# Two-layer modulated mixer step with Fourier, pooling, attention and convolution branches

A Trainium2 kernel in Tile, and a series of changes to it. Each change is traced through the code, then its result is given.

The kernel runs two layers over 384 tokens, 128 of prompt and 256 of sample, kept with channels on the partitions. Each layer forms normalised `hh` and `hl` tiles, multiplies them by streamed weights split into `hi` and `lo` parts, and feeds four gated branches whose results meet in `w_out`. Modulation for later use is computed meanwhile: `pump` takes items from a `pe` list, which use PE matmuls, and from a `dve` list, which accumulate on the Vector engine in `macc` tiles. Tiles come from pools with fixed slots per tag, and data dependences and slot releases order the engines. The early loads are also kept in the order of the code, until `in_order.close()`.

## The inputs

The reference program's inputs, by name, type and shape:

~~~text
x_prompt: float32 [1, 128, 2048]
x_sample: float32 [1, 256, 2048]
cache_k: float32 [1, 2, 4, 128, 128]
cache_v: float32 [1, 2, 4, 128, 128]
c: float32 [1, 2048]
c_ctx: float32 [2048]
norm_g: float32 [2, 2048]
w_mod: float32 [2, 2048, 6144]
b_mod: float32 [2, 6144]
w_in: float32 [2, 2048, 5632]
w_fourier: float32 [2, 512, 512]
w_pool: float32 [2, 4, 128, 128]
pool_scale: float32 [2, 512]
diff_lambda: float32 [2, 4, 64]
subln_g: float32 [2, 128]
conv_dw: float32 [2, 31, 512]
conv_dw_b: float32 [2, 512]
conv_ln_g: float32 [2, 512]
conv_ln_b: float32 [2, 512]
w_conv_pw: float32 [2, 512, 512]
w_out: float32 [2, 2048, 2048]
final_g: float32 [2048]
~~~

## The kernel

This version passes the check below.

~~~python
import math
from contextlib import ExitStack
import concourse.bass as bass
import concourse.tile as tile
from concourse import mybir
from concourse._compat import with_exitstack
F32 = mybir.dt.float32
F32R = mybir.dt.float32r
AF = mybir.ActivationFunctionType
ALU = mybir.AluOpType
AX = mybir.AxisListType
P = 128
D = 2048
SEQ = 128
DEC = 256
NT = SEQ + DEC
DEPTH = 2
KC = D // P
BR = 512
NIN = 11 * BR
GRID_W = 64
EPS = 1e-6
WINDOWS = (2, 4, 8, 16)
CONV_W = 31
TB = NT // P
F_X, F_G, P_X, P_G, Q_, K_, V_, A_G, C_A, C_B, C_G = range(11)
Y_F, Y_P, Y_A, Y_C = range(4)
VEC_EARLY = [("c_ctx", KC), ("c", KC), ("norm_g", DEPTH * KC), ("b_mod", DEPTH * 3 * KC)]
VEC_LATE = [("final_g", KC), ("dw_b", 8), ("ln_g", 8), ("ln_b", 8), ("pscale", 8), ("subln", DEPTH),
            ("dw", DEPTH * CONV_W * 4)]
CONST_PARTS = VEC_EARLY + [
    ("ident", 128),
] + VEC_LATE + [
    ("cdft", 256),
    ("dft_p", 256),
    ("dft_e", 256),
    ("dft_o", 256),
    ("cos", 256),
    ("sin", 256),
    ("edge", 64),
]
CONST_OFF = {}
_o = 0
for _n, _w in CONST_PARTS:
    CONST_OFF[_n] = (_o, _w)
    _o += _w
CONST_COLS = _o
@with_exitstack
def mixer_step(
    ctx: ExitStack,
    tc: tile.TileContext,
    x_in, cache_k, cache_v, consts, lam, packs,
    y_prompt, y_sample, new_k, new_v,
):
    nc = tc.nc
    PRIO = 1000
    PE0, PE1, DV0, DV1 = 78, 45, 61, 34
    NS, NG = 3, 1
    WF, WP, WQ, WC = 3, 2, 3, 0
    YC1, YC2, YC3, YT = 1, 4, 1, 2
    NB1, NB2 = 2, 2
    YA = 5
    BP = 2
    one = ctx.enter_context(tc.tile_pool(name="one", bufs=1))
    big = {n: ctx.enter_context(tc.tile_pool(name="p" + n, bufs=k))
           for n, k in (("H", 8), ("X", 4), ("M", 4), ("Y", 5))}
    cvp = ctx.enter_context(tc.tile_pool(name="cvp", bufs=1))
    pbp = ctx.enter_context(tc.tile_pool(name="pbp", bufs=4))
    cap = ctx.enter_context(tc.tile_pool(name="cap", bufs=1))
    rawp = ctx.enter_context(tc.tile_pool(name="rawp", bufs=5))
    hip = ctx.enter_context(tc.tile_pool(name="hip", bufs=3))
    lop = ctx.enter_context(tc.tile_pool(name="lop", bufs=3))
    kvp = ctx.enter_context(tc.tile_pool(name="kvp", bufs=2))
    tiny = ctx.enter_context(tc.tile_pool(name="tiny", bufs=2))
    tmpp = ctx.enter_context(tc.tile_pool(name="tmpp", bufs=2))
    mmp = ctx.enter_context(tc.tile_pool(name="mmp", bufs=4, space=bass.MemoryType.PSUM))
    smp = ctx.enter_context(tc.tile_pool(name="smp", bufs=3, space=bass.MemoryType.PSUM))
    mdp = ctx.enter_context(tc.tile_pool(name="mdp", bufs=1, space=bass.MemoryType.PSUM))
    drp = ctx.enter_context(tc.tile_pool(name="drp", bufs=1, space=bass.MemoryType.DRAM))
    uid = [0]
    def nm(s):
        uid[0] += 1
        return f"{s}_{uid[0]}"
    def gtile(pool, s, shape=(P, 4, NT), dt=F32):
        return big[pool].tile(list(shape), dt, tag=pool, name=nm(s))
    def cvtile(s):
        return cvp.tile([P, 4, 432], F32, tag="cv", name=nm(s))
    def sm(s, shape=(P, 512)):
        return smp.tile(list(shape), F32, tag="sm", name=nm(s))
    def tt(out, a, b, op, eng=None):
        (eng or nc.vector).tensor_tensor(out=out, in0=a, in1=b, op=op)
    def stt(out, a, s, b, op0, op1):
        nc.vector.scalar_tensor_tensor(out=out, in0=a, scalar=s, in1=b, op0=op0, op1=op1)
    def act(out, a, func, **kw):
        nc.scalar.activation(out=out, in_=a, func=func, **kw)
    def copy_a(out, a, scale=1.0):
        nc.scalar.activation(out=out, in_=a, func=AF.Copy, scale=scale)
    cst = one.tile([P, CONST_COLS], F32, tag="cst", name="cst")
    def cview(n):
        o, w = CONST_OFF[n]
        return cst[:, o:o + w]
    ident = cview("ident")
    cdft = cview("cdft")
    dft_p = cview("dft_p")
    dft_e = cview("dft_e")
    dft_o = cview("dft_o")
    cos_t = cview("cos")
    sin_t = cview("sin")
    edge = cview("edge").rearrange("p (g e) -> p g e", g=4)
    ones = one.tile([P, P], F32, tag="ones", name="ones")
    nc.vector.memset(ones, 1.0)
    eps_t = one.tile([P, 1], F32, tag="eps", name="eps_t")
    nc.vector.memset(eps_t, EPS)
    cmod = one.tile([P, KC, 32], F32, tag="cmod", name="cmod")
    nc.vector.memset(cmod, 0.0)
    pick = one.tile([P, 2, 32], F32, tag="pick", name="pick")
    nc.vector.memset(pick, 0.0)
    for v in range(2):
        nc.vector.memset(pick[:, v, v:v + 1], 1.0)
    in_order = ExitStack()
    in_order.enter_context(tc.manual_schedule(engines={mybir.EngineType.SP}))
    o1 = CONST_OFF["ident"][0] + P
    nc.sync.dma_start(out=cst[:, :o1], in_=consts[:, :o1])
    xT = []
    for g in range(4):
        xT.append(gtile("X", "xT"))
        nc.sync.dma_start(out=xT[g], in_=x_in[g])
    act(cmod[:, :, 0], cview("c_ctx"), AF.Silu)
    act(cmod[:, :, 1], cview("c"), AF.Silu)
    warm = one.tile([P, 1], F32, tag="warm", name="warm")
    act(warm, cmod[:, 0, 2:3], AF.Sqrt, bias=eps_t[:, 0:1])
    ncol = cview("norm_g")
    bcol = cview("b_mod")
    xd = [drp.tile([P, 4, NT], F32, tag=f"xd{g}", name=f"xd{g}") for g in range(4)]
    ssq = sm("ssq")
    for g in range(4):
        xsq = gtile("M", "xsq0")
        for b in range(4):
            act(xsq[:, b, :], xT[g][:, b, :], AF.Square)
            for t in range(TB):
                nc.tensor.matmul(ssq[:, t:t + 1], lhsT=xsq[:, b, t * P:(t + 1) * P], rhs=ones[:, 0:1],
                                 start=g == 0 and b == 0 and t == 0, stop=g == 3 and b == 3 and t == TB - 1)
    dwc = cview("dw").rearrange("p (l t b) -> p l t b", l=DEPTH, b=4)
    def late_vectors():
        nc.sync.dma_start(out=cst[:, o1:], in_=consts[:, o1:])
        nc.vector.tensor_scalar(out=cview("dw"), in0=cview("dw"), scalar1=0.5, scalar2=None, op0=ALU.mult)
    def col(n, i, k=1):
        return cview(n)[:, i:i + k]
    nlam = one.tile([P, DEPTH], F32, tag="nlam", name="nlam")
    lam_init = [0.8 - 0.6 * math.exp(-0.3 * l) for l in range(DEPTH)]
    def make_lambda():
        lbc = kvp.tile([P, DEPTH * 4 * 64], F32, tag="kv", name="lbc")
        nc.sync.dma_start(out=lbc, in_=lam)
        lv = lbc.rearrange("p (l f d) -> p l f d", l=DEPTH, f=4)
        lprod = gtile("X", "lprod", (P, DEPTH, 2, 64))
        for l in range(DEPTH):
            tt(lprod[:, l], lv[:, l, 0::2, :], lv[:, l, 1::2, :], ALU.mult)
        lsum = tiny.tile([P, DEPTH, 2], F32, tag="lsum", name="lsum")
        nc.vector.tensor_reduce(out=lsum, in_=lprod, axis=AX.X, op=ALU.add)
        lexp = tiny.tile([P, DEPTH, 2], F32, tag="lexp", name="lexp")
        act(lexp, lsum, AF.Exp)
        for l in range(DEPTH):
            stt(nlam[:, l:l + 1], lexp[:, l, 1:2], -lam_init[l], lexp[:, l, 0:1], ALU.add, ALU.subtract)
    prio = [None]
    def ahead():
        return tc.high_priority(offset=PRIO if prio[0] else 0)
    def wtile(src, nk=None, shape=(P, 2, 512)):
        nk = nk or shape[1]
        n = shape[2]
        w = nk * n
        raw = rawp.tile(list(shape), F32, tag="raw", name=nm("raw"))
        hi = hip.tile([P, 1024], F32R, tag="hi", name=nm("hi"))
        lo = lop.tile([P, 1024], F32R, tag="lo", name=nm("lo"))
        r = raw.rearrange("p a b -> p (a b)")[:, :w]
        with ahead():
            nc.sync.dma_start(out=raw[:, :nk], in_=src)
            copy_a(hi[:, :w], r)
            tt(lo[:, :w], r, hi[:, :w].bitcast(F32), ALU.subtract)
        def part(t):
            def at(j, cs=slice(0, n)):
                return t[:, j * n + cs.start:j * n + cs.stop]
            return at
        return part(hi), part(lo)
    def w_src(name, l, k0, c0, nk=2, n=512):
        def rows(a):
            return a[l, k0 * P:(k0 + nk) * P, c0:c0 + n].reshape(nk, P, n).transpose(1, 0, 2)
        return packs[name].take(rows, (P, nk, n))
    AB = [one.tile([P, KC, 2, 2], F32, tag=f"AB{l}", name=f"AB{l}") for l in range(DEPTH)]
    GT = [one.tile([P, KC, 2], F32, tag=f"GT{l}", name=f"GT{l}") for l in range(DEPTH)]
    mod_ps = {}
    MOD = ("shift", "scale", "gate")
    def mod_items(l, segs, nk):
        return [(l, segs, k0, nk) for k0 in range(0, KC, nk)]
    def mod_item(l, segs, k0, nk):
        nb = sum(n for _, _, n in segs)
        w = nb * P
        if prio[0]:
            raw = rawp.tile([P, nk, nb, P], F32, tag="raw", name=nm("mraw"))
        else:
            raw = gtile("Y", "mraw", (P, nk, nb, P))
        with ahead():
            def rows(a):
                parts = []
                for kind, b0, n in segs:
                    c0 = MOD.index(kind) * D + b0 * P
                    parts.append(a[l, k0 * P:(k0 + nk) * P, c0:c0 + n * P].reshape(nk, P, n, P))
                import numpy as np
                return np.concatenate(parts, axis=2).transpose(1, 0, 2, 3)
            nc.sync.dma_start(out=raw, in_=packs["w_mod"].take(rows, (P, nk, nb, P)))
        key = (l, segs)
        if k0 == 0:
            mod_ps[key] = mdp.tile([P, 512], F32, tag="md", name=nm("mod"))
        ps = mod_ps[key]
        for j in range(nk):
            for q in range(4):
                qs = slice(32 * q, 32 * q + 32)
                nc.tensor.matmul(ps[qs, 0:nb * 32].rearrange("p (b n) -> p b n", n=32), lhsT=cmod[:, k0 + j, :],
                                 rhs=raw[:, j, :, qs], start=(k0 + j == 0), stop=(k0 + j == KC - 1))
        if k0 + nk == KC:
            del mod_ps[key]
            T = one.tile([P, 8, 32], F32, tag="S", name=nm("T"))
            nc.vector.transpose(out=T[:, 0:nb, :].rearrange("p b n -> p (b n)"), in_=ps[:, 0:nb * 32])
            o = 0
            for kind, b0, n in segs:
                mod_store(l, kind, b0, n, T[:, o:o + n, 0:2])
                o += n
    def mod_store(l, kind, b0, n, mp):
        def bc(t, o):
            return t[:, o:o + n].unsqueeze(2).to_broadcast([P, n, 2])
        bias = bc(bcol, (l * 3 + MOD.index(kind)) * KC + b0)
        if kind == "shift":
            tt(AB[l][:, b0:b0 + n, 1, :], mp, bias, ALU.add)
        elif kind == "scale":
            tt(mp, mp, bias, ALU.add)
            stt(AB[l][:, b0:b0 + n, 0, :], mp, 1.0, bc(ncol, l * KC + b0), ALU.add, ALU.mult)
        else:
            tt(GT[l][:, b0:b0 + n, :], mp, bias, ALU.add)
    def mod_group(l, k0, nk):
        return mod_items(l, (("shift", k0, nk), ("scale", k0, nk)), 4 // nk)
    def mod_wide(l, kind, k0):
        return mod_items(l, ((kind, k0, 8),), 1)
    def side_items(l, kind, b0):
        return [(l, kind, b0, k) for k in range(KC)]
    side_acc = {}
    side_pool = ["X"]
    def side_item(l, kind, b0, k):
        pool = side_pool[0]
        key = (l, kind, b0)
        if k == 0:
            side_acc[key] = [gtile(pool, "macc", (P, 1024)) for _ in range(2)]
        acc = side_acc[key]
        raw = gtile(pool, "sraw", (P, 1, 1024))
        c0 = MOD.index(kind) * D + b0 * P
        with ahead():
            nc.sync.dma_start(out=raw, in_=w_src("w_mod", l, k, c0, 1, 1024))
        for v in range(2):
            cv = cmod[:, k, v:v + 1]
            if k == 0:
                nc.vector.tensor_scalar(out=acc[v], in0=raw[:, 0, :], scalar1=cv, scalar2=None, op0=ALU.mult)
            else:
                stt(acc[v], raw[:, 0, :], cv, acc[v], ALU.mult, ALU.add)
        if k + 1 == KC:
            del side_acc[key]
            ps = sm("mds", (P, 8, 32))
            for q in range(4):
                qs = slice(32 * q, 32 * q + 32)
                for v in range(2):
                    nc.tensor.matmul(ps[qs], lhsT=pick[:, v, :], rhs=acc[v].rearrange("p (b n) -> p b n", n=P)[:, :, qs],
                                     start=v == 0, stop=v == 1)
            T = one.tile([P, 8, 32], F32, tag="S", name=nm("T"))
            nc.vector.transpose(out=T.rearrange("p b n -> p (b n)"), in_=ps.rearrange("p b n -> p (b n)"))
            mod_store(l, kind, b0, 8, T[:, :, 0:2])
    fill = {"pe": [], "dve": []}
    rate = {"pe": 0.0, "dve": 0.0}
    due = {"pe": 0.0, "dve": 0.0}
    burst = {"pe": BP, "dve": 1}
    def pump(flush=False):
        step()
        for e, item in (("pe", mod_item), ("dve", side_item)):
            due[e] += rate[e]
            if fill[e] and (due[e] >= burst[e] or flush):
                n = len(fill[e]) if flush else int(due[e])
                for _ in range(min(n, len(fill[e]))):
                    due[e] -= 1.0
                    item(*fill[e].pop(0))
            if not fill[e]:
                due[e] = 0.0
    tasks = []
    def start(gen):
        tasks.append(gen)
        return gen
    def advance(gen):
        try:
            next(gen)
        except StopIteration:
            tasks.remove(gen)
    def finish(*gens):
        for gen in gens:
            while gen in tasks:
                advance(gen)
    def step():
        for gen in list(tasks):
            advance(gen)
    def share(l, units, n_side):
        n_pe = len(units) - n_side
        for kind, b0 in units[:n_pe]:
            fill["pe"].extend(mod_wide(l, kind, b0))
        for kind, b0 in units[n_pe:]:
            fill["dve"].extend(side_items(l, kind, b0))
    def pe_mods(n):
        for _ in range(min(n, len(fill["pe"]))):
            mod_item(*fill["pe"].pop(0))
    def set_rate(e, tiles):
        rate[e] = len(fill[e]) / tiles
    SEG = ((0, SEQ, 0), (SEQ, NT, 1))
    def rstd_cols(src_ap, n, scale):
        s = tiny.tile([P, n], F32, tag=f"sq{n}", name=nm("sq"))
        act(s, src_ap, AF.Sqrt, scale=scale, bias=eps_t[:, 0:1])
        r = tiny.tile([P, n], F32, tag=f"rs{n}", name=nm("rs"))
        nc.vector.reciprocal(out=r, in_=s)
        return r
    def bcast_tokens(r):
        dg = tmpp.tile([P, TB, P], F32, tag="t1", name=nm("dg"))
        for t in range(TB):
            nc.vector.tensor_scalar(out=dg[:, t, :], in0=ident, scalar1=r[:, t:t + 1], scalar2=None, op0=ALU.mult)
        bc = sm("bc")
        nc.tensor.matmul(bc[:, :NT], lhsT=ones, rhs=dg.rearrange("p t k -> p (t k)"))
        return bc
    def token_sums(st, acc, start=True, stop=True):
        for t in range(TB):
            nc.tensor.matmul(st[:, t:t + 1], lhsT=acc[:, t * P:(t + 1) * P], rhs=ones[:, 0:1], start=start and t == 0,
                             stop=stop and t == TB - 1)
        return st[:, 0:TB]
    def make_h(l, xT, bc, kcs, hh, hl):
        for kc in kcs:
            g, b = divmod(kc, 4)
            tmp = tmpp.tile([P, NT], F32, tag="t1", name=nm("ht"))
            for a, z, v in SEG:
                stt(tmp[:, a:z], xT[g][:, b, a:z], AB[l][:, kc, 0, v:v + 1], bc[:, a:z], ALU.mult, ALU.mult)
            for a, z, v in SEG:
                act(hh[g][:, b, a:z], tmp[:, a:z], AF.Identity, bias=AB[l][:, kc, 1, v:v + 1])
            for a, z, v in SEG:
                stt(hl[g][:, b, a:z], tmp[:, a:z], AB[l][:, kc, 1, v:v + 1], hh[g][:, b, a:z].bitcast(F32),
                    ALU.add, ALU.subtract)
    def mm3(ps, wh, wl, ah, al, start, stop):
        nc.tensor.matmul(ps, lhsT=wh, rhs=ah, start=start, stop=False)
        nc.tensor.matmul(ps, lhsT=wh, rhs=al, start=False, stop=False)
        nc.tensor.matmul(ps, lhsT=wl, rhs=ah, start=False, stop=stop)
    def main_tile(ps4, hi, lo, kcs, ah, al, start, stop):
        for j, kc in enumerate(kcs):
            g, kb = divmod(kc, 4)
            for b in range(4):
                cs = slice(b * P, (b + 1) * P)
                mm3(ps4[b][:, :NT], hi(j, cs), lo(j, cs), ah[g][:, kb, :], al[g][:, kb, :],
                    start and j == 0, stop and j == len(kcs) - 1)
    def in_chunk(l, ci, hh, hl):
        ps4 = [mmp.tile([P, 512], F32, tag="mm", name=nm("mm")) for _ in range(4)]
        for kt in range(8):
            hi, lo = wtile(w_src("w_in", l, 2 * kt, ci * BR))
            main_tile(ps4, hi, lo, (2 * kt, 2 * kt + 1), hh, hl, kt == 0, kt == 7)
            pump()
        return ps4
    def v_chunk(l, hh, hl):
        ps3 = [mmp.tile([P, 512], F32, tag="mm", name=nm("mm")) for _ in range(TB)]
        for kt in range(8):
            hi, lo = wtile(w_src("w_in", l, 2 * kt, V_ * BR))
            for j in range(2):
                kc = 2 * kt + j
                g, kb = divmod(kc, 4)
                for t in range(TB):
                    ts = slice(t * P, (t + 1) * P)
                    st = kt == 0 and j == 0
                    sp = kt == 7 and j == 1
                    nc.tensor.matmul(ps3[t], lhsT=hh[g][:, kb, ts], rhs=hi(j), start=st, stop=False)
                    nc.tensor.matmul(ps3[t], lhsT=hh[g][:, kb, ts], rhs=lo(j), start=False, stop=False)
                    nc.tensor.matmul(ps3[t], lhsT=hl[g][:, kb, ts], rhs=hi(j), start=False, stop=sp)
            pump()
        return ps3
    def split(src, nmx):
        hi = gtile("Y", nmx + "h", dt=F32R)
        copy_a(hi, src)
        lo = gtile("Y", nmx + "l", dt=F32R)
        tt(lo, src, hi.bitcast(F32), ALU.subtract)
        return hi, lo
    def small_proj(name, l, src, done, wait):
        for _ in range(wait):
            yield
        ah, al = src
        wt = [wtile(w_src(name, l, 2 * kt, 0)) for kt in range(2)]
        for b in range(4):
            cs = slice(b * P, (b + 1) * P)
            ps = sm("sp")
            for kc in range(4):
                hi, lo = wt[kc // 2]
                mm3(ps[:, :NT], hi(kc % 2, cs), lo(kc % 2, cs), ah[:, kc, :], al[:, kc, :], kc == 0, kc == 3)
            done(b, ps[:, :NT])
    PP0, PS0 = 8, 8 + SEQ + 8
    PEND = PS0 + DEC + 8
    def pbtile(t):
        return pbp.tile([P, PEND], F32, tag="pb", name=nm(t))
    UL = CONV_W // 2
    UP, US = UL, UL + SEQ + UL
    UEND = US + DEC + UL
    def glu_tanh(src, th=None):
        if th is None:
            th = gtile("M", "th")
        for b in range(4):
            act(th[:, b, :], src(b), AF.Tanh, scale=0.5)
        return th
    def glu_u(src, th):
        u = cvtile("u")
        nc.gpsimd.memset(u[:, :, 0:UP], 0.0)
        nc.gpsimd.memset(u[:, :, UP + SEQ:US], 0.0)
        nc.gpsimd.memset(u[:, :, US + DEC:UEND], 0.0)
        for b in range(4):
            s = src(b)
            stt(u[:, b, UP:UP + SEQ], th[:, b, 0:SEQ], 1.0, s[:, 0:SEQ], ALU.add, ALU.mult)
            stt(u[:, b, US:US + DEC], th[:, b, SEQ:NT], 1.0, s[:, SEQ:NT], ALU.add, ALU.mult)
        return u
    def conv(l, u):
        y = u[:, :, 0:NT]
        n = UEND - 2 * UL
        for b in range(4):
            acc = cap.tile([P, UEND - 2 * UL], F32, tag="ca", name=nm("cacc"))
            act(acc[:, 0:n], u[:, b, 0:n], AF.Identity, scale=dwc[:, l, 0, b:b + 1], bias=col("dw_b", l * 4 + b))
            for t in range(1, CONV_W - 1):
                stt(acc[:, 0:n], u[:, b, t:t + n], dwc[:, l, t, b:b + 1], acc[:, 0:n], ALU.mult, ALU.add)
            t = CONV_W - 1
            for a, z, p0 in ((0, SEQ, 0), (SEQ, NT, SEQ + UL)):
                w = z - a
                stt(y[:, b, a:z], u[:, b, t + p0:t + p0 + w], dwc[:, l, t, b:b + 1], acc[:, p0:p0 + w],
                    ALU.mult, ALU.add)
        return y
    def conv_norm(l, y, hi, lo):
        s1 = tmpp.tile([P, NT], F32, tag="t1", name=nm("lsum"))
        nc.vector.tensor_reduce(out=s1, in_=y.rearrange("p b t -> p t b"), axis=AX.X, op=ALU.add)
        for _ in range(YC1):
            yield
        m = sm("mean")
        nc.tensor.matmul(m[:, :NT], lhsT=ones, rhs=s1)
        mb = tmpp.tile([P, NT], F32, tag="t1", name=nm("lmean"))
        copy_a(mb, m[:, :NT], scale=1.0 / BR)
        tt(y, y, mb.unsqueeze(1).to_broadcast([P, 4, NT]), ALU.subtract)
        sq = gtile("M", "csq")
        act(sq, y, AF.Square)
        s2 = tmpp.tile([P, NT], F32, tag="t1", name=nm("lsq"))
        nc.vector.tensor_reduce(out=s2, in_=sq.rearrange("p b t -> p t b"), axis=AX.X, op=ALU.add)
        for _ in range(YC2):
            yield
        r = rstd_cols(token_sums(sm("st"), s2), TB, 1.0 / BR)
        for _ in range(YC3):
            yield
        bc = bcast_tokens(r)
        for b in range(4):
            tt(y[:, b, :], y[:, b, :], bc[:, :NT], ALU.mult)
        for b in range(4):
            act(y[:, b, :], y[:, b, :], AF.Silu, scale=col("ln_g", l * 4 + b), bias=col("ln_b", l * 4 + b))
            copy_a(hi[:, b, :], y[:, b, :])
            tt(lo[:, b, :], y[:, b, :], hi[:, b, :].bitcast(F32), ALU.subtract)
    def rope(x):
        sh = gtile("X", "rsh")
        m1 = gtile("X", "rm")
        n4 = [P, 4, DEC]
        mask = [(i + 16) % 32 for i in range(32)]
        shv = sh[:, :, 0:DEC]
        for b in range(4):
            nc.vector.stream_shuffle(sh[:, b, 0:DEC], x[:, b, SEQ:NT], mask)
        tt(m1[:, :, 0:DEC], x[:, :, SEQ:NT], cos_t.unsqueeze(1).to_broadcast(n4), ALU.mult)
        tt(shv, shv, sin_t.unsqueeze(1).to_broadcast(n4), ALU.mult)
        tt(x[:, :, SEQ:NT], m1[:, :, 0:DEC], shv, ALU.add)
    def keys(l, k, q, kc):
        with ahead():
            nc.sync.dma_start(out=kc, in_=cache_k[l])
        yield
        nc.sync.dma_start(out=new_k[l], in_=k[:, :, 0:SEQ])
        yield
        rope(k)
        yield
        rope(q)
    def attention(l, q, k, kctx, v, cv, mix):
        sums = tiny.tile([P, 12, 2], F32, tag="sums", name=nm("sums"))
        nmx = tiny.tile([P, 12, 2], F32, tag="nmx", name=nm("nmx"))
        ss = tiny.tile([P, 12], F32, tag="ss", name=nm("ss"))
        otok = gtile("M", "otok", (P, TB, 4, P))
        def normalize(dst, p1, p2, i, n):
            r = tiny.tile([P, n, 2], F32, tag=f"r{n}", name=nm("r"))
            nc.vector.reciprocal(out=r, in_=sums[:, i:i + n, :])
            for k in range(n):
                copy_a(p1(k), p1(k), scale=r[:, k, 0:1])
                nc.vector.tensor_scalar(out=r[:, k, 1:2], in0=r[:, k, 1:2], scalar1=nlam[:, l:l + 1], scalar2=None,
                                        op0=ALU.mult)
                stt(dst(k), p2(k), r[:, k, 1:2], p1(k), ALU.mult, ALU.add)
        pp = gtile("X", "pp", (P, 3, 4, P))
        sc = [sm("scp", (P, 4, P)) for _ in range(2)]
        for h in range(4):
            for m in range(2):
                ms = slice(64 * m, 64 * m + 64)
                nc.tensor.matmul(sc[m][:, h, :], lhsT=q[ms, h, 0:SEQ], rhs=k[ms, h, 0:SEQ])
        for m in range(2):
            nc.vector.tensor_reduce(out=nmx[:, 0:4, m], in_=sc[m], axis=AX.X, op=ALU.max)
        nc.vector.tensor_scalar(out=nmx[:, 0:4, :], in0=nmx[:, 0:4, :], scalar1=-0.125, scalar2=None, op0=ALU.mult)
        for h in range(4):
            for m in range(2):
                act(pp[:, m, h, :], sc[m][:, h, :], AF.Exp, scale=0.125, bias=nmx[:, h, m:m + 1],
                    accum_out=sums[:, h, m:m + 1])
        normalize(lambda k: pp[:, 2, k, :], lambda k: pp[:, 0, k, :], lambda k: pp[:, 1, k, :], 0, 4)
        for _ in range(YA):
            yield
        ps = sm("apT", (P, 4, P))
        for h in range(4):
            nc.tensor.transpose(ps[:, h, :], pp[:, 2, h, :], ident)
        nc.scalar.copy(out=pp[:, 0], in_=ps)
        yield
        ps = sm("apo", (P, 4, P))
        for h in range(4):
            nc.tensor.matmul(ps[:, h, :], lhsT=pp[:, 0, h, :], rhs=v[:, 0, h * P:(h + 1) * P])
        for h in range(4):
            act(pp[:, 1, h, :], ps[:, h, :], AF.Square, accum_out=ss[:, h:h + 1])
        nc.scalar.copy(out=otok[:, 0], in_=ps)
        yield
        for h in range(4):
            i = 4 + 2 * h
            pt = gtile("X", "pt", (P, 2, 2, NT))
            scs = {}
            for qb in range(2):
                for m in range(2):
                    scs[qb, m] = sm("scs")
                for cs, kk in ((slice(0, P), kctx[:, h, :]), (slice(P, NT), k[:, h, SEQ:NT])):
                    for m in range(2):
                        ms = slice(64 * m, 64 * m + 64)
                        qs = q[ms, h, SEQ + qb * P:SEQ + (qb + 1) * P]
                        nc.tensor.matmul(scs[qb, m][:, cs], lhsT=qs, rhs=kk[ms])
                for m in range(2):
                    nc.vector.tensor_reduce(out=nmx[:, i + qb, m:m + 1], in_=scs[qb, m][:, :NT], axis=AX.X,
                                            op=ALU.max)
                nc.vector.tensor_scalar(out=nmx[:, i + qb, :], in0=nmx[:, i + qb, :], scalar1=-0.125, scalar2=None,
                                        op0=ALU.mult)
                for m in range(2):
                    act(pt[:, qb, m, :], scs[qb, m][:, :NT], AF.Exp, scale=0.125, bias=nmx[:, i + qb, m:m + 1],
                        accum_out=sums[:, i + qb, m:m + 1])
                yield
            normalize(lambda k: pt[:, k, 0, :], lambda k: pt[:, k, 0, :], lambda k: pt[:, k, 1, :], i, 2)
            for _ in range(YT):
                yield
            aT = gtile("X", "aT", (P, 3, 2, P))
            for qb in range(2):
                ps = sm("asT", (P, 4, P))
                for kb in range(3):
                    nc.tensor.transpose(ps[:, kb, :], pt[:, qb, 0, kb * P:(kb + 1) * P], ident)
                nc.scalar.copy(out=aT[:, :, qb, :], in_=ps[:, 0:3, :])
            yield
            ps = sm("aso", (P, 4, P))
            for qb in range(2):
                for kb in range(3):
                    vv = cv[:, h, :] if kb == 0 else v[:, kb, h * P:(h + 1) * P]
                    nc.tensor.matmul(ps[:, qb, :], lhsT=aT[:, kb, qb, :], rhs=vv, start=(kb == 0), stop=(kb == 2))
            for qb in range(2):
                act(pt[:, qb, 1, 0:P], ps[:, qb, :], AF.Square, accum_out=ss[:, i + qb:i + qb + 1])
            nc.scalar.copy(out=otok[:, 1:3, h, :], in_=ps[:, 0:2, :])
        r = rstd_cols(ss, 12, 1.0 / P)
        for h in range(4):
            copy_a(otok[:, 0, h, :], otok[:, 0, h, :], scale=r[:, h:h + 1])
            for qb in range(2):
                i = 4 + 2 * h + qb
                copy_a(otok[:, 1 + qb, h, :], otok[:, 1 + qb, h, :], scale=r[:, i:i + 1])
        yield
        sg = tiny.tile([P, 1], F32, tag="sg", name=nm("sg"))
        nc.vector.tensor_scalar(out=sg, in0=col("subln", l), scalar1=1.0 - lam_init[l], scalar2=None, op0=ALU.mult)
        for h in range(4):
            ps = sm("oT")
            for t in range(TB):
                nc.tensor.transpose(ps[:, t * P:(t + 1) * P], otok[:, t, h, :], ident)
            copy_a(mix[:, h, :], ps[:, :NT], scale=sg[:, 0:1])
    def fourier(fx, fm):
        def stage_a(t, gh):
            ps = sm("fa", (P, 2, 256))
            for g in range(2):
                nc.tensor.matmul(ps[:, g, :], lhsT=fx[:, 2 * gh + g, t * P:(t + 1) * P], rhs=cdft)
            return ps
        U = []
        for gh in range(2):
            u = gtile("Y", "u", (P, 3, 2, 256))
            U.append(u)
            nc.scalar.copy(out=u[:, 0], in_=stage_a(0, gh))
            nc.scalar.copy(out=u[:, 1], in_=stage_a(1, gh))
            ps = stage_a(2, gh)
            tt(u[:, 2], u[:, 1], ps, ALU.subtract)
            tt(u[:, 1], u[:, 1], ps, ALU.add)
            yield
        fh, fl = (gtile("Y", n, dt=F32R) for n in ("fmh", "fml"))
        fm.extend((fh, fl))
        for g in range(4):
            ps = sm("fb")
            for k, w in enumerate((dft_p, dft_e, dft_o)):
                for i in range(2):
                    cs = slice(i * P, (i + 1) * P)
                    nc.tensor.matmul(ps[:, k * P:(k + 1) * P], lhsT=U[g // 2][:, k, g % 2, cs], rhs=w[:, cs],
                                     start=(i == 0), stop=(i == 1))
            src = ps[:, SEQ:NT].rearrange("p (e m) -> p m e", e=2)
            hs = fh[:, g, SEQ:NT].rearrange("p (m e) -> p m e", e=2)
            ls = fl[:, g, SEQ:NT].rearrange("p (m e) -> p m e", e=2)
            copy_a(fh[:, g, 0:SEQ], ps[:, 0:SEQ])
            copy_a(hs, src)
            tt(fl[:, g, 0:SEQ], ps[:, 0:SEQ], fh[:, g, 0:SEQ].bitcast(F32), ALU.subtract)
            tt(ls, src, hs.bitcast(F32), ALU.subtract)
            if g % 2:
                yield
    def pool_mix(l, px):
        E = PEND
        for g, w in enumerate(WINDOWS):
            x, t1 = pbtile("px"), pbtile("pt1")
            nc.gpsimd.memset(x[:, 0:PP0], 0.0)
            nc.gpsimd.memset(x[:, PP0 + SEQ:PS0], 0.0)
            nc.gpsimd.memset(x[:, PS0 + DEC:PEND], 0.0)
            nc.scalar.copy(out=x[:, PP0:PP0 + SEQ], in_=px[:, g, 0:SEQ])
            nc.scalar.copy(out=x[:, PS0:PS0 + DEC], in_=px[:, g, SEQ:NT])
            tt(t1[:, 1:E], x[:, 0:E - 1], x[:, 1:E], ALU.add)
            t = t1
            if w >= 4:
                t2 = pbtile("pt2")
                tt(t2[:, 2:E - 1], t1[:, 1:E - 2], t1[:, 3:E], ALU.add)
                t = t2
            if w >= 8:
                tt(t1[:, 4:E - 3], t2[:, 2:E - 5], t2[:, 6:E - 1], ALU.add)
                t = t1
            if w >= 16:
                tt(t2[:, 8:E - 7], t1[:, 4:E - 11], t1[:, 12:E - 3], ALU.add)
                t = t2
            for s0, n in ((PP0, SEQ), (PS0, DEC)):
                tt(t[:, s0:s0 + 8], t[:, s0:s0 + 8], edge[:, g, 0:8], ALU.mult)
                tt(t[:, s0 + n - 8:s0 + n], t[:, s0 + n - 8:s0 + n], edge[:, g, 8:16], ALU.mult)
            for a, z, s0 in ((0, SEQ, PP0), (SEQ, NT, PS0)):
                stt(px[:, g, a:z], t[:, s0:s0 + z - a], 1.0 / w, x[:, s0:s0 + z - a], ALU.mult, ALU.subtract)
    def pool_proj(l, px, mix):
        for _ in range(WP):
            yield
        ph, plo = split(px, "pl")
        for _ in range(WQ):
            yield
        hi, lo = wtile(packs["w_pool"].take(lambda a: a[l].transpose(1, 0, 2), (P, 4, P)), shape=(P, 4, P))
        for g in range(4):
            ps = sm("pp")
            mm3(ps[:, :NT], hi(g), lo(g), ph[:, g, :], plo[:, g, :], True, True)
            copy_a(mix[:, g, :], ps[:, :NT], scale=col("pscale", l * 4 + g))
    def gate_mul(ps4, mix, yh, yl, last=False):
        sg = [pbtile("sg") for _ in range(4)]
        for b in range(4):
            act(sg[b][:, :NT], ps4[b][:, :NT], AF.Silu)
        if last:
            act(warm, sg[3][:, 0:1], AF.Square)
            act(warm, warm, AF.Sqrt, bias=eps_t[:, 0:1])
        for b in range(4):
            tt(mix[:, b, :], mix[:, b, :], sg[b][:, :NT], ALU.mult)
            copy_a(yh[:, b, :], mix[:, b, :])
            tt(yl[:, b, :], mix[:, b, :], yh[:, b, :].bitcast(F32), ALU.subtract)
    def evac4(ps4, pool, s):
        t = gtile(pool, s)
        for b in range(4):
            nc.scalar.copy(out=t[:, b, :], in_=ps4[b][:, :NT])
        return t
    stat = ssq[:, 0:TB]
    for l in range(DEPTH):
        bc_ps = bcast_tokens(rstd_cols(stat, TB, 1.0 / D))
        bc = one.tile([P, NT], F32, tag="bs", name=nm("bcs"))
        copy_a(bc, bc_ps[:, :NT])
        hh = [gtile("H", "hh", dt=F32R) for _ in range(4)]
        hl = [gtile("H", "hl", dt=F32R) for _ in range(4)]
        res = {}
        if l == 0:
            lead = (C_B, C_A, K_, Q_)
            groups = [(0, 1), (1, 1)] + [(k, 2) for k in range(2, KC, 2)]
            for it in mod_group(0, *groups[0]):
                mod_item(*it)
            kcs = (0,)
            make_h(0, xT, bc, kcs, hh, hl)
            acc = {}
            for gi, (k0, nk) in enumerate(groups):
                last = gi + 1 == len(groups)
                nxt = mod_wide(0, "gate", 0)[:8] if last else mod_group(0, *groups[gi + 1])
                quota = (1, 1, 2, 0) if len(nxt) == 4 else (2, 2, 4, 0)
                kcs = tuple(range(k0, k0 + nk))
                for ci, nq in zip(lead, quota):
                    ps4 = [mmp.tile([P, 512], F32, tag="mm", name=nm("mm")) for _ in range(4)]
                    hi, lo = wtile(w_src("w_in", 0, k0, ci * BR, nk), nk)
                    for it in nxt[:nq]:
                        mod_item(*it)
                    nxt = nxt[nq:]
                    if nq == 0 and not last:
                        k1, nk1 = groups[gi + 1]
                        make_h(0, xT, bc, range(k1, k1 + nk1), hh, hl)
                    main_tile(ps4, hi, lo, kcs, hh, hl, True, True)
                    if gi == 0:
                        acc[ci] = evac4(ps4, "M", "acc")
                    else:
                        for b in range(4):
                            tt(acc[ci][:, b, :], acc[ci][:, b, :], ps4[b][:, :NT], ALU.add)
                if last:
                    late_vectors()
            prio[0] = True
            in_order.close()
            make_lambda()
            fill["pe"].extend(mod_wide(0, "gate", 0)[8:] + mod_wide(0, "gate", 8))
            share(1, [(kind, b0) for b0 in range(0, KC, 8) for kind in ("shift", "scale")], NS)
            set_rate("pe", PE0)
            src = {ci: (lambda b, ci=ci: acc[ci][:, b, :]) for ci in lead}
            th = glu_tanh(src[C_B], acc[C_B])
            u = glu_u(src[C_A], th)
            k, q = acc[K_], acc[Q_]
        else:
            side_pool[0] = "X"
            set_rate("pe", PE1)
            make_h(l, xT, bc_ps, range(2), hh, hl)
            make_h(l, xT, bc, range(2, KC), hh, hl)
            ps4 = in_chunk(l, C_B, hh, hl)
            th = glu_tanh(lambda b: ps4[b][:, :NT])
            ps4b = in_chunk(l, C_A, hh, hl)
            u = glu_u(lambda b: ps4b[b][:, :NT], th)
            k = evac4(in_chunk(l, K_, hh, hl), "M", "k")
            q = evac4(in_chunk(l, Q_, hh, hl), "M", "q")
        kctx = kvp.tile([P, 4, P], F32, tag="kv", name=nm("kctx"))
        cv = kvp.tile([P, 4, P], F32, tag="kv", name=nm("cv"))
        nc.sync.dma_start(out=cv, in_=cache_v[l])
        kt = start(keys(l, k, q, kctx))
        ps3 = v_chunk(l, hh, hl)
        v = gtile("M", "v", (P, TB, 512))
        for t in range(TB):
            nc.scalar.copy(out=v[:, t, :], in_=ps3[t])
        nc.sync.dma_start(out=new_v[l], in_=v[:, 0, :])
        finish(kt)
        yh, yl = {}, {}
        def gate(ci, yi, mix, *need):
            ps4 = in_chunk(l, ci, hh, hl)
            finish(*need)
            yh[yi] = gtile("M" if yi == Y_C else "Y", "yh", dt=F32R)
            yl[yi] = gtile("M" if yi in (Y_P, Y_C) else "Y", "yl", dt=F32R)
            gate_mul(ps4, mix, yh[yi], yl[yi], yi == Y_C)
        mix_a = gtile("M", "mixa")
        at = start(attention(l, q, k, kctx, v, cv, mix_a))
        fx = evac4(in_chunk(l, F_X, hh, hl), "Y", "fx")
        fm = []
        ft = start(fourier(fx, fm))
        px = evac4(in_chunk(l, P_X, hh, hl), "Y", "px")
        finish(ft)
        pool_mix(l, px)
        gate(A_G, Y_A, mix_a, at)
        mix_f = gtile("M", "mixf")
        mix_p = gtile("M", "mixp")
        ft = start(small_proj("w_fourier", l, fm, lambda b, ps: nc.scalar.copy(out=mix_f[:, b, :], in_=ps), WF))
        pt = start(pool_proj(l, px, mix_p))
        gate(F_G, Y_F, mix_f, ft, pt)
        set_rate("dve", (DV0, DV1)[l])
        y = conv(l, u)
        cs = [gtile("M", n, dt=F32R) for n in ("csh", "csl")]
        ct = start(conv_norm(l, y, *cs))
        gate(P_G, Y_P, mix_p, ct)
        mix_c = gtile("M", "mixc")
        ct = start(small_proj("w_conv_pw", l, cs, lambda b, ps: nc.scalar.copy(out=mix_c[:, b, :], in_=ps), WC))
        gate(C_G, Y_C, mix_c, ct)
        while any(k[0] == l for k in side_acc):
            side_item(*fill["dve"].pop(0))
        side_pool[0] = "H"
        xr = []
        for g in range(4):
            xr.append(gtile("X", "xr"))
            nc.sync.dma_start(out=xr[g], in_=x_in[g] if l == 0 else xd[g])
        xT = xr
        order = [yi * 2 + i for yi in (Y_A, Y_F, Y_P, Y_C) for i in range(2)]
        sacc = one.tile([P, NT], F32, tag="bs", name=nm("sacc"))
        final = l == DEPTH - 1
        tots = []
        def finish_block(g, b, ps, outs):
            kc = 4 * g + b
            x = xT[g][:, b, :]
            for a, z, vv in SEG:
                stt(x[:, a:z], ps[:, a:z], GT[l][:, kc, vv:vv + 1], x[:, a:z], ALU.mult, ALU.add)
            if kc == 0:
                act(sacc, x, AF.Square)
            else:
                sq = tmpp.tile([P, NT], F32, tag="t1", name=nm("xsq"))
                act(sq, x, AF.Square)
                if kc < KC - 1:
                    tt(sacc, sacc, sq, ALU.add)
                else:
                    tots.append(token_sums(tots[0], sq, start=False))
            if final:
                copy_a(x, x, scale=col("final_g", kc))
                for t in range(TB):
                    nc.tensor.transpose(outs[t][:, b * P:(b + 1) * P], x[:, t * P:(t + 1) * P], ident)
        otk = []
        for g in range(4):
            ps4 = [mmp.tile([P, 512], F32, tag="mm", name=nm("mm")) for _ in range(4)]
            if g < 3:
                for i, kt in enumerate(order):
                    hi, lo = wtile(w_src("w_out", l, 2 * kt, g * BR))
                    main_tile(ps4, hi, lo, (2 * kt, 2 * kt + 1), yh, yl, i == 0, i == 7)
                    pump()
            outs = [sm("otp") for _ in range(TB)] if final else None
            for b in range(4):
                if g == 3:
                    c0 = g * BR + b * P
                    for k0 in range(0, KC, 8):
                        hi, lo = wtile(w_src("w_out", l, k0, c0, 8, P), shape=(P, 8, P))
                        for j in range(8):
                            kc = k0 + j
                            mm3(ps4[b][:, :NT], hi(j), lo(j), yh[kc // 4][:, kc % 4, :],
                                yl[kc // 4][:, kc % 4, :], kc == 0, kc == KC - 1)
                        pump()
                        if b == 3 and k0 == 0:
                            tots.append(mdp.tile([P, 512], F32, tag="md", name=nm("st")) if final else sm("st"))
                            token_sums(tots[0], sacc, stop=False)
                finish_block(g, b, ps4[b], outs)
            if not final:
                nc.sync.dma_start(out=xd[g], in_=xT[g])
            elif g < 3:
                ot = gtile("H", "ot", (P, TB, BR))
                for t in range(TB):
                    nc.scalar.copy(out=ot[:, t, :], in_=outs[t])
                otk.append([ot[:, t, :] for t in range(TB)])
            else:
                otk.append(outs)
        pump(flush=True)
        rate["pe"] = rate["dve"] = 0.0
        if not final:
            share(1, [("gate", b0) for b0 in range(0, KC, 8)], NG)
            pe_mods(NB1)
        stat = tots[1]
        if not final:
            pe_mods(NB2)
    r = rstd_cols(stat, TB, 1.0 / D)
    n = 0
    for g in range(4):
        res = gtile("H", "res", (P, TB, BR))
        for t in range(TB):
            if n % 5 in (1, 3):
                copy_a(res[:, t, :], otk[g][t], scale=r[:, t:t + 1])
            else:
                nc.vector.tensor_scalar(out=res[:, t, :], in0=otk[g][t], scalar1=r[:, t:t + 1], scalar2=None,
                                        op0=ALU.mult)
            n += 1
            cs = slice(g * BR, (g + 1) * BR)
            dst = y_prompt[0, :, cs] if t == 0 else y_sample[0, (t - 1) * P:t * P, cs]
            nc.sync.dma_start(out=dst, in_=res[:, t, :])
def shape_constants():
    import numpy as np
    def dft(n, s):
        k = np.arange(n)
        a = 2.0 * np.pi * ((k[:, None] * k[None, :]) % n) / n
        return np.cos(a) / math.sqrt(s), np.sin(a) / math.sqrt(s)
    parts = {"ident": np.eye(P)}
    cc, sc = dft(P, P)
    parts["cdft"] = np.concatenate([cc, -sc], axis=1)
    parts["dft_p"] = np.concatenate(dft(SEQ, SEQ), axis=1)
    cs, ss = dft(DEC, DEC)
    parts["dft_e"] = np.concatenate([cs[0:P, 0::2], ss[0:P, 0::2]], axis=1)
    parts["dft_o"] = np.concatenate([cs[0:P, 1::2], ss[0:P, 1::2]], axis=1)
    nf = 16
    inv = np.float32(10000.0) ** (-np.arange(nf, dtype=np.float32) / np.float32(nf))
    pos = np.arange(DEC)
    t = np.stack([pos // GRID_W, pos % GRID_W]).astype(np.float32)
    cos = np.zeros((P, DEC))
    sin = np.zeros((P, DEC))
    for p in range(P):
        ax, half, f = (p % 64) // 32, (p % 32) // 16, p % 16
        ang = (t[ax] * inv[f]).astype(np.float64)
        cos[p] = np.cos(ang)
        sin[p] = np.sin(ang) * (1.0 if half else -1.0)
    parts["cos"], parts["sin"] = cos, sin
    edge = np.zeros((4, 16))
    for g, w in enumerate(WINDOWS):
        for i in range(8):
            edge[g, i] = w / (min(i + w // 2, SEQ) - max(i - w // 2, 0))
            j = SEQ - 8 + i
            edge[g, 8 + i] = w / (min(j + w // 2, SEQ) - max(j - w // 2, 0))
    parts["edge"] = np.broadcast_to(edge.reshape(1, 64), (P, 64))
    return parts
WEIGHTS = ("w_in", "w_mod", "w_out", "w_fourier", "w_pool", "w_conv_pw")
_OUTS = [((1, SEQ, D), "float32"), ((1, DEC, D), "float32"), ((DEPTH, P, 4, SEQ), "float32"),
         ((DEPTH, SEQ, BR), "float32")]
class Pack:
    def __init__(self, ap, size):
        self.ap, self.size, self.at, self.parts = ap, size, 0, []
    def take(self, rows, shape):
        n = math.prod(shape)
        assert self.at + n <= self.size
        flat = self.ap[self.at:self.at + n]
        self.at += n
        self.parts.append(rows)
        if len(shape) == 3:
            return flat.rearrange("(p a b) -> p a b", p=shape[0], a=shape[1])
        return flat.rearrange("(p a b c) -> p a b c", p=shape[0], a=shape[1], b=shape[2])
    def array(self, a):
        import numpy as np
        assert self.at == self.size
        return np.concatenate([np.ascontiguousarray(rows(a)).ravel() for rows in self.parts])
def channel_columns(i):
    import numpy as np
    def cols(a):
        return np.asarray(a, np.float32).reshape(-1, P).T
    parts = {"c_ctx": cols(i["c_ctx"]), "c": cols(i["c"]), "norm_g": cols(i["norm_g"]), "b_mod": cols(i["b_mod"]),
             "final_g": cols(i["final_g"]), "dw_b": cols(i["conv_dw_b"]), "ln_g": cols(i["conv_ln_g"]),
             "ln_b": cols(i["conv_ln_b"]), "pscale": cols(i["pool_scale"]), "subln": cols(i["subln_g"]),
             "dw": cols(i["conv_dw"])}
    parts.update(shape_constants())
    return np.ascontiguousarray(np.concatenate([parts[n] for n, _ in CONST_PARTS], axis=1).astype(np.float32))
def kernel(**inputs):
    import numpy as _np
    import concourse.bacc as _bacc
    import concourse.tile as _tile
    from concourse import mybir as _mybir
    from concourse.bass_utils import run_bass_kernel_spmd as _run
    i = {n: _np.ascontiguousarray(a) for n, a in inputs.items()}
    nc = _bacc.Bacc("TRN2", target_bir_lowering=False, num_devices=1)
    f32 = _mybir.dt.from_np(_np.dtype("float32"))
    x = _np.concatenate([i["x_prompt"][0], i["x_sample"][0]], axis=0)
    arrays = {
        "in_x_dram": x.T.reshape(4, 4, P, NT).transpose(0, 2, 1, 3),
        "in_cache_k_dram": i["cache_k"][0].transpose(0, 3, 1, 2),
        "in_cache_v_dram": i["cache_v"][0].transpose(0, 2, 1, 3),
        "in_consts_dram": channel_columns(i),
        "in_lambda_dram": _np.broadcast_to(i["diff_lambda"].reshape(1, -1), (P, i["diff_lambda"].size)),
    }
    arrays = {n: _np.ascontiguousarray(a) for n, a in arrays.items()}
    args = [nc.dram_tensor(n, a.shape, f32, kind="ExternalInput").ap() for n, a in arrays.items()]
    packs = {}
    for n in WEIGHTS:
        size = i[n].size
        packs[n] = Pack(nc.dram_tensor(f"in_{n}_dram", (size,), f32, kind="ExternalInput").ap(), size)
    args.append(packs)
    for k, (shape, dtype) in enumerate(_OUTS):
        dt = _mybir.dt.from_np(_np.dtype(dtype))
        args.append(nc.dram_tensor(f"out_{k}_dram", shape, dt, kind="ExternalOutput").ap())
    with _tile.TileContext(nc) as tc:
        mixer_step(tc, *args)
    for n in WEIGHTS:
        arrays[f"in_{n}_dram"] = packs[n].array(i[n])
    r = _run(nc, [arrays], core_ids=[0])
    y_prompt, y_sample, nk, nv = (r.results[0][f"out_{k}_dram"] for k in range(len(_OUTS)))
    new_k = _np.ascontiguousarray(nk.transpose(0, 2, 3, 1))[None]
    new_v = _np.ascontiguousarray(nv.reshape(DEPTH, SEQ, 4, P).transpose(0, 2, 1, 3))[None]
    return y_prompt, y_sample, new_k, new_v
~~~

## The check

Each version is built for the chip and then run in the instruction-level simulator with its race detector on. The run must end, and the outputs must be finite and agree with the reference within bounds. A version can fail by a data race (a PSUM bank conflict among them), a semaphore race, a deadlock, NaN or inf, wrong values, a read of memory that it has not written, or a refusal by the build. The simulator fills memory that was never written with NaN and refuses most reads of bytes that still belong to an earlier tile. Tile gives a tile its slot at its first write; tiles of one tag take their slots in the order in which the code first writes them, while other ready work may be reordered; a deadlock over slots is found when the kernel is built.

## Change 1, to the kernel above

~~~diff
--- before.py
+++ after.py
@@ -55,7 +55,7 @@
     nc = tc.nc
     PRIO = 1000
     PE0, PE1, DV0, DV1 = 78, 45, 61, 34
-    NS, NG = 3, 1
+    NS, NG = 5, 2
     WF, WP, WQ, WC = 3, 2, 3, 0
     YC1, YC2, YC3, YT = 1, 4, 1, 2
     NB1, NB2 = 2, 2
~~~

The change raises `NS` from 3 to 5 and `NG` from 1 to 2, which alters how `share` divides the modulation units between the `pe` and `dve` lists. Two things are to be checked: whether the slices taken with `n_pe` still send every unit to exactly one list, and whether the `macc` tiles held in pool `X` can be released before the `xr` and `st` tiles depend on their release.

The first `share` call has four units, so `n_pe` is 4 - 5 = -1: `units[:-1]` gives three to `pe` and `units[-1:]` gives `("scale", 8)` to `dve`. The gate call has `n_pe` 0 and gives both units to `dve`. Every unit is queued once.

`set_rate` spreads 16 side items over 61 pumps. `P_G` and `C_G` pump 16 times, so four items are done when layer 0 reaches `xr`. The key's layer is 1, so the loop testing `k[0] == l` drains nothing. Two `macc` tiles keep two of the four `X` slots, `xr[0]` and `xr[1]` take the rest, and `xr[2]` waits.

The `w_out` loops pump 32 times more, which makes twelve items; the last four come in `pump(flush=True)`. Only the last item's matmuls into `mds` release `macc`. `mds` has tag `sm`, and the code writes `st` of that tag first. `st` sums `sacc`, which needs `finish_block` on `xr[2]`. So `xr[2]` waits for `macc`, `macc` for `mds`, `mds` for `st`, and `st` for `xr[2]`: a deadlock.

Verdict: it deadlocks.

Result: the version deadlocked.

~~~text
DeadlockException: Deadlock detected!
Tile xr_811_5364 (needed by I-5365, InstDMACopy from kernel.py::765) is waiting for a slot of tag 'X' of pool 'pX' (bufs=4); all of that tag's slots are held by macc_724_4772, macc_725_4773, xr_809_5360, xr_810_5362.
Tile mm_940_6326 (needed by I-6336, InstMatmult from kernel.py::346) is waiting for a slot of tag 'mm' of pool 'mmp' (bufs=4); all of that tag's slots are held by mm_899_6014, mm_900_6015, mm_901_6016, mm_902_6017.
Tile hi_956_6430 (needed by I-6433, InstActivation from kernel.py::97) is waiting for a slot of tag 'hi' of pool 'hip' (bufs=3); all of that tag's slots are held by hi_945_6331, hi_948_6361, hi_953_6400.
[cut]
~~~

## Change 2, to the kernel above

This one passes the check and is taken as given; a later change starts from it.

~~~diff
--- before.py
+++ after.py
@@ -164,6 +164,21 @@
     prio = [None]
     def ahead():
         return tc.high_priority(offset=PRIO if prio[0] else 0)
+    def halves(raw, src, widths):
+        flat = raw.rearrange("p a b -> p (a b)") if len(raw.shape) == 3 else raw
+        hs, ls = [], []
+        with ahead():
+            nc.sync.dma_start(out=src[0], in_=src[1])
+        for i, w in enumerate(widths):
+            hi = hip.tile([P, 512], F32R, tag="hi", name=nm("hi"))
+            lo = lop.tile([P, 512], F32R, tag="lo", name=nm("lo"))
+            r = flat[:, 512 * i:512 * i + w]
+            with ahead():
+                copy_a(hi[:, :w], r)
+                tt(lo[:, :w], r, hi[:, :w].bitcast(F32), ALU.subtract)
+            hs.append(hi)
+            ls.append(lo)
+        return hs, ls
     def wtile(src, nk=None, shape=(P, 2, 512)):
         nk = nk or shape[1]
         n = shape[2]
~~~

## Change 3, on top of change 2

~~~diff
--- before.py
+++ after.py
@@ -55,7 +55,7 @@
     nc = tc.nc
     PRIO = 1000
     PE0, PE1, DV0, DV1 = 78, 45, 61, 34
-    NS, NG = 3, 1
+    NS, NG = 5, 2
     WF, WP, WQ, WC = 3, 2, 3, 0
     YC1, YC2, YC3, YT = 1, 4, 1, 2
     NB1, NB2 = 2, 2
@@ -68,8 +68,8 @@
     pbp = ctx.enter_context(tc.tile_pool(name="pbp", bufs=4))
     cap = ctx.enter_context(tc.tile_pool(name="cap", bufs=1))
     rawp = ctx.enter_context(tc.tile_pool(name="rawp", bufs=5))
-    hip = ctx.enter_context(tc.tile_pool(name="hip", bufs=3))
-    lop = ctx.enter_context(tc.tile_pool(name="lop", bufs=3))
+    hip = ctx.enter_context(tc.tile_pool(name="hip", bufs=6))
+    lop = ctx.enter_context(tc.tile_pool(name="lop", bufs=6))
     kvp = ctx.enter_context(tc.tile_pool(name="kvp", bufs=2))
     tiny = ctx.enter_context(tc.tile_pool(name="tiny", bufs=2))
     tmpp = ctx.enter_context(tc.tile_pool(name="tmpp", bufs=2))
@@ -182,20 +182,14 @@
     def wtile(src, nk=None, shape=(P, 2, 512)):
         nk = nk or shape[1]
         n = shape[2]
-        w = nk * n
         raw = rawp.tile(list(shape), F32, tag="raw", name=nm("raw"))
-        hi = hip.tile([P, 1024], F32R, tag="hi", name=nm("hi"))
-        lo = lop.tile([P, 1024], F32R, tag="lo", name=nm("lo"))
-        r = raw.rearrange("p a b -> p (a b)")[:, :w]
-        with ahead():
-            nc.sync.dma_start(out=raw[:, :nk], in_=src)
-            copy_a(hi[:, :w], r)
-            tt(lo[:, :w], r, hi[:, :w].bitcast(F32), ALU.subtract)
-        def part(t):
+        hs, ls = halves(raw, (raw[:, :nk], src), [min(512, nk * n - o) for o in range(0, nk * n, 512)])
+        def part(ts):
             def at(j, cs=slice(0, n)):
-                return t[:, j * n + cs.start:j * n + cs.stop]
+                i, o = divmod(j * n, 512)
+                return ts[i][:, o + cs.start:o + cs.stop]
             return at
-        return part(hi), part(lo)
+        return part(hs), part(ls)
     def w_src(name, l, k0, c0, nk=2, n=512):
         def rows(a):
             return a[l, k0 * P:(k0 + nk) * P, c0:c0 + n].reshape(nk, P, n).transpose(1, 0, 2)
@@ -255,36 +249,37 @@
     def mod_wide(l, kind, k0):
         return mod_items(l, ((kind, k0, 8),), 1)
     def side_items(l, kind, b0):
-        return [(l, kind, b0, k) for k in range(KC)]
+        return [(l, kind, b0, k0) for k0 in range(0, KC, 2)]
     side_acc = {}
     side_pool = ["X"]
-    def side_item(l, kind, b0, k):
+    def side_item(l, kind, b0, k0):
         pool = side_pool[0]
         key = (l, kind, b0)
-        if k == 0:
-            side_acc[key] = [gtile(pool, "macc", (P, 1024)) for _ in range(2)]
+        if k0 == 0:
+            side_acc[key] = gtile(pool, "macc", (P, 2, 512))
         acc = side_acc[key]
-        raw = gtile(pool, "sraw", (P, 1, 1024))
+        raw = gtile(pool, "sraw", (P, 2, 512))
         c0 = MOD.index(kind) * D + b0 * P
         with ahead():
-            nc.sync.dma_start(out=raw, in_=w_src("w_mod", l, k, c0, 1, 1024))
-        for v in range(2):
-            cv = cmod[:, k, v:v + 1]
-            if k == 0:
-                nc.vector.tensor_scalar(out=acc[v], in0=raw[:, 0, :], scalar1=cv, scalar2=None, op0=ALU.mult)
-            else:
-                stt(acc[v], raw[:, 0, :], cv, acc[v], ALU.mult, ALU.add)
-        if k + 1 == KC:
+            nc.sync.dma_start(out=raw, in_=w_src("w_mod", l, k0, c0))
+        for j in range(2):
+            for v in range(2):
+                cv = cmod[:, k0 + j, v:v + 1]
+                if k0 + j == 0:
+                    nc.vector.tensor_scalar(out=acc[:, v, :], in0=raw[:, j, :], scalar1=cv, scalar2=None, op0=ALU.mult)
+                else:
+                    stt(acc[:, v, :], raw[:, j, :], cv, acc[:, v, :], ALU.mult, ALU.add)
+        if k0 + 2 == KC:
             del side_acc[key]
-            ps = sm("mds", (P, 8, 32))
-            for q in range(4):
-                qs = slice(32 * q, 32 * q + 32)
-                for v in range(2):
-                    nc.tensor.matmul(ps[qs], lhsT=pick[:, v, :], rhs=acc[v].rearrange("p (b n) -> p b n", n=P)[:, :, qs],
-                                     start=v == 0, stop=v == 1)
-            T = one.tile([P, 8, 32], F32, tag="S", name=nm("T"))
-            nc.vector.transpose(out=T.rearrange("p b n -> p (b n)"), in_=ps.rearrange("p b n -> p (b n)"))
-            mod_store(l, kind, b0, 8, T[:, :, 0:2])
+            ps = sm("mds", (P, 2, 4, 32))
+            av = acc.rearrange("p v (b n) -> p v b n", n=P)
+            for v in range(2):
+                for q in range(4):
+                    qs = slice(32 * q, 32 * q + 32)
+                    nc.tensor.matmul(ps[qs, v], lhsT=ones[:, 0:32], rhs=av[:, v, :, qs])
+            T = one.tile([P, 2, 4, 32], F32, tag="S", name=nm("T"))
+            nc.vector.transpose(out=T.rearrange("p v b n -> p (v b n)"), in_=ps.rearrange("p v b n -> p (v b n)"))
+            mod_store(l, kind, b0, 4, T[:, :, :, 0].rearrange("p v b -> p b v"))
     fill = {"pe": [], "dve": []}
     rate = {"pe": 0.0, "dve": 0.0}
     due = {"pe": 0.0, "dve": 0.0}
@@ -318,8 +313,12 @@
             advance(gen)
     def share(l, units, n_side):
         n_pe = len(units) - n_side
-        for kind, b0 in units[:n_pe]:
-            fill["pe"].extend(mod_wide(l, kind, b0))
+        for i in range(n_pe):
+            kind, b0 = units[i]
+            if i % 2 == 0 and i + 1 < n_pe and units[i + 1] == (kind, b0 + 4):
+                fill["pe"].extend(mod_wide(l, kind, b0))
+            elif not (i % 2 and units[i - 1] == (kind, b0 - 4)):
+                fill["pe"].extend(mod_items(l, ((kind, b0, 4),), 2))
         for kind, b0 in units[n_pe:]:
             fill["dve"].extend(side_items(l, kind, b0))
     def pe_mods(n):
@@ -715,7 +714,7 @@
             in_order.close()
             make_lambda()
             fill["pe"].extend(mod_wide(0, "gate", 0)[8:] + mod_wide(0, "gate", 8))
-            share(1, [(kind, b0) for b0 in range(0, KC, 8) for kind in ("shift", "scale")], NS)
+            share(1, [(kind, b0) for b0 in range(0, KC, 4) for kind in ("shift", "scale")], NS)
             set_rate("pe", PE0)
             src = {ci: (lambda b, ci=ci: acc[ci][:, b, :]) for ci in lead}
             th = glu_tanh(src[C_B], acc[C_B])
@@ -836,7 +835,7 @@
         pump(flush=True)
         rate["pe"] = rate["dve"] = 0.0
         if not final:
-            share(1, [("gate", b0) for b0 in range(0, KC, 8)], NG)
+            share(1, [("gate", b0) for b0 in range(0, KC, 4)], NG)
             pe_mods(NB1)
         stat = tots[1]
         if not final:
~~~

The change splits weights into 512-column `hi` and `lo` tiles through `halves`, and reworks `side_item` and `share` for four-block units summed with `ones`. Two things are to be checked: whether the `ones` matmuls and the transpose into `T` hand `mod_store` the right sum for each block and vector, and whether six slots each of `hi` and `lo` cover all halves that `small_proj` holds at once.

Eight items of two row blocks put all 16 products with `cmod` into `acc` by `k0 + 2 == KC`. Each matmul with `lhsT=ones[:, 0:32]` adds 128 partitions and writes the sum to all 32 rows of one quadrant; four `q` and two `v` fill `ps`. A start clears written-bits, not data, as the Trainium skill states under "PSUM — Partial Sum Buffer", so the second `v` spares the first. The 32 by 32 transpose puts channel 32q + n of block b at that partition of `T[:, v, b, 0]`, and the `p b v` view is the `[P, 4, 2]` that `mod_store` takes.

`small_proj` holds two `wtile` results of two halves each, four of six slots per tag, and its matmuls wait for no later half.

Layer 0 reaches `xr` after 16 of 61 pumps, with ten of 40 side items run and one `macc` open in `X`. Items 11 to 16 put `sraw` in `H`, whose `hh` and `hl` are no longer read after `C_G`. Item 16 closes that `macc` at pump 25, in `g == 1` and before `st`, while `xr[3]` is first needed in `g == 3`. In layer 1 seven of 16 gate items have run by `xr`, and the `while` loop runs the eighth, which closes the open unit.

Verdict: it passes the check.

Result: the version passed the check.

## Change 4, on top of change 3

~~~diff
--- before.py
+++ after.py
@@ -55,7 +55,7 @@
     nc = tc.nc
     PRIO = 1000
     PE0, PE1, DV0, DV1 = 78, 45, 61, 34
-    NS, NG = 5, 2
+    NS, NG = 3, 1
     WF, WP, WQ, WC = 3, 2, 3, 0
     YC1, YC2, YC3, YT = 1, 4, 1, 2
     NB1, NB2 = 2, 2
@@ -113,10 +113,6 @@
     nc.vector.memset(eps_t, EPS)
     cmod = one.tile([P, KC, 32], F32, tag="cmod", name="cmod")
     nc.vector.memset(cmod, 0.0)
-    pick = one.tile([P, 2, 32], F32, tag="pick", name="pick")
-    nc.vector.memset(pick, 0.0)
-    for v in range(2):
-        nc.vector.memset(pick[:, v, v:v + 1], 1.0)
     in_order = ExitStack()
     in_order.enter_context(tc.manual_schedule(engines={mybir.EngineType.SP}))
     o1 = CONST_OFF["ident"][0] + P
~~~

The change sets `NS` and `NG` to 3 and 1 with four-block units, and deletes the `pick` tile with its memsets. Two things are to be checked: whether `share`, with `n_pe` of 5 and then 3, queues every block of `AB[1]` and `GT[1]` exactly once, and whether a `macc` tile still open in pool `X` is released before the `xr` tiles need its slot.

Eight units meet `n_pe` 5. No adjacent pair in `units[:5]` has one kind, so each goes through `mod_items`: shift 0, 4, 8 and scale 0, 4. The `dve` list gets scale 8, shift 12 and scale 12, which completes `AB[1]`. The gate call has `n_pe` 3: index 0 queues `mod_wide` for blocks 0 to 7, index 1 is skipped, index 2 queues 8 to 11, and `dve` gets 12 to 15 of `GT[1]`.

Layer 0 spreads 24 side items over 61 pumps, and 16 pumps precede `xr`, so six of the eight items of scale 8 have run. Its `macc` holds one `X` slot, three `xr` tiles take the rest, and `xr[3]` waits. Item eight comes at pump 21, in `g == 0`; its `sraw` uses `H`, free once `C_G` has read `hh` and `hl`, and its `mds` precedes `st`. None of that needs `xr`, and `xr[3]` is first read in `g == 3`. In layer 1 the `while` loop drains the open unit before `xr`.

Verdict: it passes the check.

Result: the version passed the check.
